# A change to a kernel

A Trainium2 kernel in raw Bass. Each change is traced through the code before it is run; then its result is given, and at the end why.

## The inputs

From the reference program:

~~~python
D_MODEL = 1024
BATCH = 1
SEQ = 1024
DEPTH = 1
DEC_BATCH = 8
DEC_SEQ = 4
PAST_LEN = 4096
PAGE_SIZE = 128
D_MIX = D_MODEL
HG_WIDTH = D_MIX // 2
HG_HEADS = 4
HG_DK = HG_WIDTH // HG_HEADS
HG_DV = HG_DK
HG_CHUNK = 64
NSA_WIDTH = D_MIX - HG_WIDTH
NSA_HEADS = 8
NSA_DK = NSA_WIDTH // NSA_HEADS
NSA_KV_HEADS = 2
NSA_GROUP = NSA_HEADS // NSA_KV_HEADS
CMP_STRIDE = 16
CMP_BLOCK = 32
CMP_PARTS = CMP_BLOCK // CMP_STRIDE
CMP_HIDDEN = 4 * NSA_DK
SLC_BLOCK = 64
SLC_TOPK = 16
WINDOW = 512
WIN_QBLOCK = 128
SLC_QBLOCK = 16
N_KV_SLOTS = 4
D_FF = 2816
CONV_W = 3
EPS = 1e-6
COL_KV = N_KV_SLOTS * NSA_KV_HEADS * NSA_DK
COL_WIN = 2 * NSA_KV_HEADS * NSA_DK
COL_GATE = 3 * NSA_HEADS
SPLITS = (HG_WIDTH, HG_WIDTH, HG_WIDTH, HG_WIDTH, NSA_WIDTH, COL_KV, COL_WIN, COL_GATE)
D_IN = 4 * HG_WIDTH + NSA_WIDTH + COL_KV + COL_WIN + COL_GATE
kernel_name = "hgrn2_nsa_convffn_hybrid_step"
_drawn_inputs = setup_inputs
def setup_inputs(seed: int = 0) -> dict:
    key = jax.random.key(seed)
    ks = jax.random.split(key, 24)
    f32 = jnp.float32
    nrm = lambda k, shape, scale=1.0: scale * jax.random.normal(k, shape, f32)
    n_pages = PAST_LEN // PAGE_SIZE
    n_used = DEC_BATCH * n_pages
    n_pool = n_used + n_used // 4
    win_len = min(WINDOW, PAST_LEN)
    page_table = jax.random.permutation(ks[3], n_pool)[:n_used].reshape(DEC_BATCH, n_pages).astype(jnp.int32)
    return {
        "x_prompt": nrm(ks[0], (BATCH, SEQ, D_MODEL)),
        "x_sample": nrm(ks[1], (DEC_BATCH, DEC_SEQ, D_MODEL)),
        "cache_nsa_kv": nrm(ks[2], (DEPTH, n_pool, PAGE_SIZE, N_KV_SLOTS, NSA_KV_HEADS, NSA_DK)),
        "cache_win_kv": nrm(ks[4], (DEPTH, DEC_BATCH, win_len, 2, NSA_KV_HEADS, NSA_DK)),
        "state_hgrn": nrm(ks[5], (DEPTH, DEC_BATCH, HG_HEADS, HG_DK, HG_DV), 0.3),
        "state_ffn_conv": nrm(ks[6], (DEPTH, DEC_BATCH, CONV_W - 1, D_FF)),
        "page_table": page_table,
        "norm1": 1.0 + nrm(ks[7], (DEPTH, D_MODEL), 0.05),
        "w_in": nrm(ks[8], (DEPTH, D_MODEL, D_IN), D_MODEL ** -0.5),
        "hg_lb_logits": nrm(ks[9], (DEPTH + 1, HG_WIDTH)),
        "hg_norm": 1.0 + nrm(ks[10], (DEPTH, HG_WIDTH), 0.05),
        "cmp_pe": nrm(ks[11], (DEPTH, 2, CMP_PARTS, CMP_STRIDE, NSA_DK), 0.5),
        "cmp_w1": nrm(ks[12], (DEPTH, 2, CMP_PARTS, CMP_STRIDE, NSA_DK, CMP_HIDDEN), (CMP_BLOCK * NSA_DK) ** -0.5),
        "cmp_w2": nrm(ks[13], (DEPTH, 2, CMP_HIDDEN, NSA_DK), CMP_HIDDEN ** -0.5),
        "w_out": nrm(ks[14], (DEPTH, D_MIX, D_MODEL), D_MIX ** -0.5),
        "norm2": 1.0 + nrm(ks[15], (DEPTH, D_MODEL), 0.05),
        "w_gate": nrm(ks[16], (DEPTH, D_MODEL, D_FF), D_MODEL ** -0.5),
        "w_val": nrm(ks[17], (DEPTH, D_MODEL, D_FF), D_MODEL ** -0.5),
        "conv_w": nrm(ks[18], (DEPTH, CONV_W, D_FF), CONV_W ** -0.5),
        "conv_b": nrm(ks[19], (DEPTH, D_FF), 0.02),
        "w_down": nrm(ks[20], (DEPTH, D_FF, D_MODEL), D_FF ** -0.5),
        "norm_f": 1.0 + nrm(ks[21], (D_MODEL,), 0.05),
    }
def setup_inputs(seed=0):
    import zlib
    import numpy as np
    out = dict(_drawn_inputs(seed))
    spreads = {}
    factors = {'conv_b': 5.743}
    for name, (base, spread) in spreads.items():
        noise = np.random.default_rng([zlib.crc32(name.encode()), seed]).standard_normal(out[name].shape)
        drawn = base * np.exp(spread * noise) if base else spread * noise
        out[name] = jnp.asarray(drawn.astype(out[name].dtype))
    for name, factor in factors.items():
        out[name] = (out[name] * factor).astype(out[name].dtype)
    return out
~~~

## The kernel

This version passes the check below. Parts that the changes do not touch are left out, as marked.

~~~python
from contextlib import ExitStack
import concourse.bass as bass
from concourse import mybir
F32 = mybir.dt.float32
F32R = mybir.dt.float32r
I32 = mybir.dt.int32
U32 = mybir.dt.uint32
ALU = mybir.AluOpType
ACT = mybir.ActivationFunctionType
AX = mybir.AxisListType
P = 128
D = 1024
KD = D // P
T = 1024
DB, DS = 8, 4
# ... lines 16 to 19 left out
HH = 4
# ... lines 21 to 39 left out
class Steps:
    def __init__(self, eng, sem, base=0):
        self.eng, self.sem, self.base, self.n = eng, sem, base, 0
    def __call__(self, ins):
        self.n += 1
        ins.then_inc(self.sem, 1)
        self.eng.wait_ge(self.sem, self.base + self.n)
def shape_constants():
# ... lines 48 to 50 left out
    levels = [(s // (2 * h) == t // (2 * h)) & (s % (2 * h) < h) & (t % (2 * h) >= h) for h in HALVES if h < 32] + [s == t]
    c["c_hmask"] = np.stack(levels, 1).astype(np.float32)
    at = np.arange(P + DT)
# ... lines 54 to 75 left out
def project_in(nc, io, keep, scratch, consts_sb):
# ... lines 77 to 98 left out
    with ExitStack() as ctx:
        sb = lambda name, shape, dt=F32: ctx.enter_context(nc.sbuf_tensor(name, shape, dt))
        sem = lambda name: counted(ctx.enter_context(nc.semaphore(name)), consts_sb["used"][1])
# ... lines 102 to 111 left out
        part = sb("part", [P, 16])
# ... lines 113 to 149 left out
        def evacuate(eng, u, kind, g, a, n0, nw, copy, gate=None, lows=None):
            eng.wait_ge(unit_ready, u + 1)
# ... lines 152 to 159 left out
            else:
                j = u - first_tm
                if j >= 4:
                    eng.wait_ge(stored[j % 4], 16 * (j // 4))
# ... lines 164 to 169 left out
        def evacuated(eng, u):
            for v in (u - 1, u):
                eng.wait_ge(kept[on_act[v]], nth[v])
# ... lines 173 to 187 left out
        def _(sp):
# ... lines 189 to 202 left out
            sp.dma_start(part[:], io["c_part"]).then_inc(page_in, 16)
# ... lines 204 to 445 left out
HALVES = (64, 32, 16, 8, 4, 2, 1)
def prompt_attention(nc, io, keep, scratch, consts_sb):
# ... lines 448 to 460 left out
        for kind, qt in [(CMP, 0)] + [(kind, qt) for qt in range(NQ) for kind in (SLC, WND)]:
# ... lines 462 to 477 left out
    NU = len(units)
# ... lines 479 to 498 left out
    with ExitStack() as ctx:
        sb = lambda name, shape, dt=F32: ctx.enter_context(nc.sbuf_tensor("a4_" + name, shape, dt))
        sem = lambda name: ctx.enter_context(nc.semaphore("p4_" + name))
# ... lines 502 to 516 left out
        half = sb("half", [P, 512])
# ... lines 518 to 527 left out
        t_ready, h_ready, l_ready, pv_ready = (sem(n) for n in ("t_ready", "h_ready", "l_ready", "pv_ready"))
# ... lines 529 to 533 left out
        def fill_released(eng, f):
            u = fill_unit[f]
            b = f - u.fill0
            if u.kind == CMP:
                eng.wait_ge(cs_ready, u.fills * u.g + b + 1)
            else:
                eng.wait_ge(e_ready, u.head0 + (b + 1) * u.per)
# ... lines 541 to 601 left out
        def _(act):
# ... lines 603 to 614 left out
            def probabilities(u, b):
# ... lines 616 to 621 left out
                if b == 0 and u.dense >= 4:
                    v = dense[u.dense - 4]
                    act.wait_ge(t_ready, v.group0 + len(v.blocks))
# ... lines 625 to 628 left out
            def high_of(u, k):
                G = u.group0 + k
                act.wait_ge(t_ready, G + 1)
# ... lines 632 to 669 left out
        def _(dve):
# ... lines 671 to 688 left out
            def maximum(u, b):
# ... lines 690 to 707 left out
                nc.vector.tensor_reduce(dst, src, AX.X, ALU.max, negate=True).then_inc(max_ready, 1)
# ... lines 709 to 722 left out
            def rest_of(u, k):
# ... lines 724 to 727 left out
                nc.vector.tensor_tensor(lo, src, hi.bitcast(F32), ALU.subtract).then_inc(l_ready, 1)
# ... lines 729 to 756 left out
        def _(pe):
# ... lines 758 to 764 left out
            def scores(u, b):
# ... lines 766 to 790 left out
            def turn(u, k):
                G = u.group0 + k
                if G >= 3:
                    pe.wait_ge(l_ready, G - 2)
# ... lines 795 to 807 left out
                last.then_inc(t_ready, 1)
            def values(u, k):
# ... lines 810 to 812 left out
                pe.wait_ge(l_ready, G + 1)
# ... lines 814 to 851 left out
def project_out(nc, io, keep, scratch, consts_sb):
    ident, hf = consts_sb["ident"], keep["hf"]
    with ExitStack() as ctx:
        sb = lambda name, shape: ctx.enter_context(nc.sbuf_tensor("a5_" + name, shape, F32))
        sem = lambda name: ctx.enter_context(nc.semaphore("p5_" + name))
# ... lines 857 to 865 left out
        py = [ctx.enter_context(nc.psum_tensor(f"py{i}", [P, 512], F32)) for i in range(4)]
# ... lines 867 to 878 left out
        scaled = sem("scaled")
        quarter, BH, BL = keep["quarter"], keep["BH"], keep["BL"]
        rs = keep["hg_ss"]
        NF = FF // P
# ... lines 883 to 890 left out
        def arrived(eng, t):
            if t < FRONT:
                eng.wait_ge(soft[f"p5_front_in{t}"], 48)
            else:
                eng.wait_ge(o_in[ring(t)], 48 * ((t - FRONT) // 3 + 1) - (16 if t == NT - 1 else 0))
# ... lines 896 to 919 left out
        def _(pool):
            def normalize(t):
# ... lines 922 to 924 left out
                nc.gpsimd.tensor_tensor(x, x, rs[0:r, t, :].unsqueeze(2).to_broadcast([r, HH, P]), ALU.mult).then_inc(scaled, 1)
# ... lines 926 to 1082 left out
        def _(pe):
            def turn_o(t):
                r = rows_of(t)
                pe.wait_ge(scaled, t + 1)
# ... lines 1087 to 1133 left out
def feed_forward(nc, io, keep, scratch, consts_sb):
    ident = consts_sb["ident"]
    NF = FF // P
# ... lines 1137 to 1157 left out
    LAST = NF - 1
# ... lines 1159 to 1202 left out
    with ExitStack() as ctx:
        sb = lambda name, shape, dt=F32: ctx.enter_context(nc.sbuf_tensor("a6_" + name, shape, dt))
        sem = lambda name: ctx.enter_context(nc.semaphore("p6_" + name))
# ... lines 1206 to 1221 left out
        S = sb("S", [P, 2, 4, P])
# ... lines 1223 to 1250 left out
        (nf_in, sum_ready, ms_ready, root_ready, root_step, scaled, out_ready, act_out, t_out) = (sem(n) for n in (
# ... lines 1252 to 1288 left out
        def released(eng, n):
            u, g = n // NGR, n % NGR
            if g < NGR - 1:
                eng.wait_ge(g_used, (NGR - 1) * u + g + 1)
            else:
                eng.wait_ge(d_ready, 4 * u + 4)
# ... lines 1295 to 1300 left out
        def _(sp):
# ... lines 1302 to 1322 left out
            def last_front_out():
                for c, r in ((1, M5), (0, M3)):
                    sp.wait_ge(multiplied, multiplied_at[LAST, r, 0])
                    sp.wait_ge(added, added_at[LAST, M4, 0])
# ... lines 1327 to 1355 left out
            sp.wait_ge(L_ready, all_split(LAST))
            sp.wait_ge(c_ready, NF)
            weights_in(B11, (0, 1))
            sp.wait_ge(product, done_at[LAST, M3, 0])
# ... lines 1360 to 1398 left out
        def _(pool):
# ... lines 1400 to 1404 left out
            def rows_in(half):
                if half == 0:
                    pool.wait_ge(T_ready, sums_of(4, NGR - 1))
                    parts = [(wd12, 0, 0, 4)]
                else:
                    pool.wait_ge(wdL_ready, 6 * NGR)
                    parts = [(wd11a, 0, 0, 2), (wd11b, 0, 2, 2)]
# ... lines 1412 to 1445 left out
        def _(act):
# ... lines 1447 to 1459 left out
            def split(items):
                for what, *x in items:
                    (high_of_w if what == "w" else high_of_b)(*x)
# ... lines 1463 to 1481 left out
            def high_w(n):
                u, g = n // NGR, n % NGR
                if n < 3:
                    act.wait_ge(product, done_at[LAST, M3, 0] if n < 2 else len(order))
# ... lines 1486 to 1500 left out
            def results(u):
                for o in range(4):
                    act.wait_ge(d_ready, 4 * u + o + 1)
                    nc.scalar.copy(yT[:, (C21, C11)[u], o, 0:HW], acc(u, o, 0))
                    nc.scalar.copy(yT[:, (C21, C11)[u], o, HW:TH], acc(u, o, 1)).then_inc(u_kept, 1)
# ... lines 1506 to 1511 left out
            def squares(block, t, part=None):
                half, c = block in (C21, C22), block in (C12, C22)
                n, at = SUBS[t][1], y_at[(block, t) if part is None else (block, t, part)]
                act.wait_ge(y_ready, at)
                if at > 1:
                    act.wait_ge(ss_ready, at - 1)
                else:
                    act.wait_ge(ss_clear, 1)
                a, b = (0, 512) if part is None else ((0, 3 * P), (3 * P, 4 * P))[part]
                i = 2 * part if part else int(c)
                nc.scalar.activation(junk[0:n, a:b], y_rows(half, t)[:, 512 * c + a:512 * c + b], ACT.Square,
                                     accum_out=ss[0:n, 5 * half + t, i:i + 1]).then_inc(ss_ready, 1)
# ... lines 1524 to 1572 left out
            act.wait_ge(scaled, 5)
# ... lines 1574 to 1584 left out
        def _(dve):
# ... lines 1586 to 1615 left out
            def split(items):
                for what, *x in items:
                    {"w": low_of_w, "b": low_of_b, "less": block_difference, "third": third_sum, "fourth": fourth_sum,
                     "sums": weight_sums}[what](*x)
# ... lines 1620 to 1706 left out
            def results(u):
                for o in range(4):
                    dve.wait_ge(d_ready, 4 * u + o + 1)
                    if u < 4:
                        dve.wait_ge(u_kept, o + 1)
                    else:
                        dve.wait_ge(u_added, {4: 4, 5: 0}[u] + o + 1)
                    out, more = {2: (C22, C21), 3: (C12, C21), 4: (C12, C12), 5: (C22, C22)}[u]
                    if u == 5:
                        result(u, o, 0, C21, C21)
                        result(u, o, 1, C21, C21)
                    result(u, o, 0, out, more)
                    result(u, o, 1, out, more).then_inc(u_added, 1)
# ... lines 1720 to 1733 left out
            def means(step, a, b, squared):
                dve.wait_ge(ss_ready, squared)
                nc.vector.tensor_reduce(ms[:, a:b], ss[:, a:b, :], AX.X, ALU.add).then_inc(sum_ready, 1)
# ... lines 1737 to 1747 left out
            def times_norm(t):
                y = y_rows(1, t)[:, 512:D]
                dve.wait_ge(ss_ready, y_at[C22, t])
                nc.vector.tensor_tensor(y, y, normf[0:SUBS[t][1], 512:D], ALU.mult).then_inc(scaled, 1)
# ... lines 1752 to 1826 left out
        def _(pe):
# ... lines 1828 to 1886 left out
            def bank_free(u, o):
                if u == 0:
                    pe.wait_ge(*((kept, kept_at[LAST - 1, M4, 1]) if o == 0 else (added, len(by_dve))))
# ... lines 1890 to 1948 left out
def select(nc, io, keep, scratch, consts_sb):
    ident = consts_sb["ident"]
    z = scratch["z_tok"]
    NS = 8
# ... lines 1953 to 1955 left out
    with ExitStack() as ctx:
        sb = lambda name, shape, dt=F32: ctx.enter_context(nc.sbuf_tensor("a5_" + name, shape, dt))
        sem = lambda name: counted(ctx.enter_context(nc.semaphore("p7_" + name)), consts_sb["used"][7])
# ... lines 1959 to 2021 left out
        c_step, c_max, c_exp, c_done, pc_turned, pc_step, pc_kept, imp_ready, k_step, sel_ready, exp_ready = (sem(n) for n in (
# ... lines 2023 to 2158 left out
        def _(dve):
# ... lines 2160 to 2181 left out
            def fold(G):
                dve.wait_ge(pc_turned, G + 1)
                pcs(nc.vector.tensor_copy(PcT[:, G].rearrange("p t r -> p (t r)"), misc[:, 0:256]))
                nc.vector.tensor_reduce(PcS[:].rearrange("p t q -> p (t q)"), PcT[:, G].rearrange("p t (q r) -> p (t q) r", r=R), AX.X, ALU.add).then_inc(pc_kept, 1)
# ... lines 2186 to 2194 left out
            def masked(G):
                dve.wait_ge(exp_ready, G + 1)
# ... lines 2197 to 2280 left out
            nc.vector.tensor_reduce(coef[:].rearrange("p a k g -> p (a k g)"), gprod[:].rearrange("p a (k r) -> p (a k) r", r=R), AX.X, ALU.add).then_inc(g_kept, 1)
# ... lines 2282 to 2304 left out
        def _(pe):
# ... lines 2306 to 2342 left out
            def expand(G):
                pe.wait_ge(sel_ready, G + 1)
                nc.tensor.matmul(misc[:, 320:384], rowsum[:], sel[:], start=True, stop=True).then_inc(exp_ready, 1)
# ... lines 2346 to 2448 left out
def compress_and_scan(nc, io, keep, scratch, consts_sb):
# ... lines 2450 to 2452 left out
    NS = 8
    NU = DB + 1
# ... lines 2455 to 2457 left out
    NN = HH * NH1
    NL = len(HALVES)
    with ExitStack() as ctx:
        sb = lambda name, shape, dt=F32: ctx.enter_context(nc.sbuf_tensor("a3_" + name, shape, dt))
        sem = lambda name: counted(ctx.enter_context(nc.semaphore("p3_" + name)), consts_sb["used"][3])
        X, XP = keep["X"], keep["XP"]
# ... lines 2464 to 2476 left out
        raws = [sb("raw", [P, 512])[:], prow[:].rearrange("p k n -> p (k n)")]
# ... lines 2478 to 2493 left out
        KEt = sb("KEt", [P, 2, P])
# ... lines 2495 to 2500 stand in the diff
        S = sb("S", [P, 2, P])
# ... lines 2502 to 2515 left out
        row_ready, row_kept, bias_ready, bias_kept, q_ready = (sem(n) for n in ("row_ready", "row_kept", "bias_ready", "bias_kept", "q_ready"))
# ... lines 2517 to 2523 stand in the diff
        s_ready, s_kept, c_ready, c_kept = (sem(n) for n in ("s_ready", "s_kept", "c_ready", "c_kept"))
# ... lines 2525 to 2536 left out
        sub_ready, exp_ready, w_ready, a_done, post_step, a_kept = (sem(n) for n in (
            "sub_ready", "exp_ready", "w_ready", "a_done", "post_step", "a_kept"))
        b_done, o_kept, s_ready2, sq_ready, sc_step, o_ready, vs_ready = (sem(n) for n in (
            "b_done", "o_kept", "s_ready2", "sq_ready", "sc_step", "o_ready", "vs_ready"))
# ... lines 2541 to 2543 left out
        LAST = NS * NU
        PAIRS = NS * DB
        NSC = PAIRS // 2
        def split(at, g, a):
            s4 = pt[:].rearrange("p (h a n) -> p h a n", h=2, a=2)[DK * g:DK * g + DK]
            return s4[:, :, a, :] if at < PAIRS else s4[:, 0, a, 0:NCP]
        def part_of(x, at, g, a):
            if at >= PAIRS:
# ... lines 2552 to 2557 stand in the diff
        def halves(x, h):
            return x.rearrange("p (b t) -> p b t", t=2 * h)
        def levels(n):
            return [(l, half) for l, half in enumerate(HALVES) if unit(n)[1] < NC or 2 * half <= DS]
        def decode(n):
            return unit(n)[1] == NC
        def turn_free(eng, at, kind):
            if kind == 0 and 1 <= at <= PAIRS:
                eng.wait_ge(kt_ready, at)
# ... lines 2567 to 2573 stand in the diff
            for kind in range(3):
                eng.wait_ge(t_ready[kind], j + 1)
            eng.wait_ge(v_out[j % SLOTS], 16 * (j // SLOTS + 1))
        def states(n):
            return sum(unit(i)[1] < NC for i in range(n + 1))
        @block.gpsimd
        def _(pool):
            def differences(n):
                h, k, r, _ = unit(n)
                pool.wait_ge(hg_in[n % 4], 48 * (n // 4 + 1))
                if n >= 2:
                    pool.wait_ge(a_done, n - 1)
                a = akq[:, n % 4, 0, 0:r]
                for l, half in levels(n):
                    x, w = halves(a, half), halves(W[:, n % 2, l, 0:r], half)
                    mid = x[:, :, half - 1:half].to_broadcast([P, r // (2 * half), half])
                    nc.gpsimd.tensor_tensor(w[:, :, 0:half], mid, x[:, :, 0:half], ALU.subtract)
                    nc.gpsimd.tensor_tensor(w[:, :, half:], x[:, :, half:], mid, ALU.subtract)
                e = DS if decode(n) else P
                x = a.rearrange("p (b t) -> p b t", t=e)
                nc.gpsimd.tensor_tensor(KE[:, n % 2, 0:r].rearrange("p (b t) -> p b t", t=e), x[:, :, e - 1:e].to_broadcast([P, r // e, e]), x,
                                        ALU.subtract).then_inc(sub_ready, 1)
                if decode(n):
                    if h >= 1:
                        pool.wait_ge(d_done, 2 * h)
                    nc.gpsimd.tensor_tensor(vsel[:], vin[0:DT, n % 4].unsqueeze(1).to_broadcast([DT, DB, P]),
                                            rowsel[:].unsqueeze(2).to_broadcast([DT, DB, P]), ALU.mult).then_inc(vs_ready, 1)
            def scaled(n):
                h, k, r, _ = unit(n)
                g, o = gin[0:r, n % 4], ob[0:r, n % 3]
                pool.wait_ge(sq_ready, n + 1)
                step = Steps(pool, sc_step, n)
                step(nc.gpsimd.tensor_tensor(g, g, normw[0:r, h * P:(h + 1) * P], ALU.mult))
                nc.gpsimd.tensor_tensor(o, o, g, ALU.mult).then_inc(o_ready, 1)
            def gather(j):
# ... lines 2609 to 2612 left out
                for half in range(2):
                    i = 8 * half + j % NS
                    nc.gpsimd.indirect_dma_start(X[:, j % SLOTS, half].rearrange("p t n -> p (t n)"), None, cache,
                                                 bass.IndirectOffsetOnAxis(ap=idx[:, j // NS, i:i + 1], axis=0)).then_inc(x_in[j % SLOTS], 16)
# ... lines 2617 to 2619 left out
            differences(0)
            differences(1)
            pool.wait_ge(hc_in, 64)
            for at in range(LAST):
# ... lines 2624 to 2635 stand in the diff
            def chunk_in(n):
                h, k, r, t0 = unit(n)
# ... lines 2638 to 2663 left out
            def prompt_rows(s):
                sp.wait_ge(mm_ready[0], PAIRS - NS + s + 1)
# ... lines 2666 to 2684 left out
            def third_values():
                sp.wait_ge(mm_ready[1], PAIRS + 4)
                for i in range(SLOTS):
                    sp.wait_ge(v_out[i], 16 * (PAIRS // SLOTS))
                sp.dma_start(keep["room2"][:], scratch["v_s"][0, 2]).then_inc(consts_sb["soft"]["p7_v_in2"], 16)
            def first_values(c):
                sp.wait_ge(mm_ready[1], (PAIRS + 6, LAST)[c])
                sp.dma_start(keep["V7"][c][:], scratch["v_s"][0, c]).then_inc(consts_sb["soft"][f"p7_v_in{c}"], 16)
            def first_blocks():
                sp.wait_ge(s_ready, PAIRS)
# ... lines 2695 to 2697 left out
            def scores(n):
                sp.wait_ge(s_added, n + 1)
                sp.dma_start(scratch["s_x"][n // 4, 2 * (n % 4):2 * (n % 4) + 2].rearrange("s r x -> (s r) x"), sx[:, n % 2, :]).then_inc(s_out2[n % 2], 16)
# ... lines 2701 to 2718 left out
            for at in range(LAST):
# ... lines 2720 to 2726 left out
                if at + 1 < PAIRS:
                    values(at + 1)
                if PAIRS - NS < at <= PAIRS:
                    prompt_rows(at - PAIRS + NS - 1)
                if at == PAIRS + 1:
                    first_scores()
                    first_blocks()
                if at == PAIRS + 2:
                    second_scores()
                if at == PAIRS + 6:
                    third_values()
                if at == PAIRS + 7:
# ... lines 2739 to 2745 stand in the diff
                    if decode(n) and n // NH1 + 1 < HH:
# ... lines 2747 to 2754 stand in the diff
            for i in range(2):
                sp.wait_ge(s_out2[i], 16 * (NSC // 2))
            sp.wait_ge(c_out, 16 * DB)
            for i in range(SLOTS):
                sp.wait_ge(v_out[i], 16 * (PAIRS // SLOTS))
            for i in range(3):
                sp.wait_ge(o_out[i], 16 * len(range(i, NN, 3)))
# ... lines 2762 to 2765 left out
        def _(act):
            flat = lambda x, s: x[:, s].rearrange("p k q h -> p (k q h)")
            def exponentials(n):
                r = unit(n)[2]
                act.wait_ge(sub_ready, n + 1)
                if n >= 2:
                    act.wait_ge(o_kept, n - 1)
                    act.wait_ge(s_ready2, states(n - 2))
                    if decode(n - 2):
                        act.wait_ge(d_kept, 2 * ((n - 2) // NH1) + 2)
                ls = levels(n)
                w = W[:, n % 2, ls[0][0]:NL, 0:r]
# ... lines 2778 to 2783 stand in the diff
                nc.scalar.activation(osq[0:r], ob[0:r, n % 3], ACT.Square, accum_out=keep["hg_ss"][0:r, n % NH1, n // NH1:n // NH1 + 1]).then_inc(sq_ready, 1)
            def keep_taps(u):
                act.wait_ge(mm_ready[0], NS * u + NS)
                if u >= 1:
                    act.wait_ge(c_ready, 2 * (u - 1) + 1)
                for m in range(2):
                    nc.scalar.copy(hs[:, 0, m].rearrange("p g n -> p (g n)"), taps[m][:]).then_inc(taps_kept, 1)
            def prompt_hidden_rows(k):
                act.wait_ge(mm_ready[k], LAST)
                nc.scalar.copy(prow[:, k, :], (taps, plain)[k][0][:, 0:256]).then_inc(rows_kept, 1)
            def hidden(u, k):
                if u == 0:
                    act.wait_ge(bias_kept, 1)
                if k == 0:
                    act.wait_ge(even_ready, 2 * u + 2)
                else:
                    act.wait_ge(mm_ready[1], NS * u + NS)
                    if u >= 1:
                        act.wait_ge(c_ready, 2 * (u - 1) + 2)
                for m in range(2):
                    x = hs[:, k, m].rearrange("p g n -> p (g n)")
                    last = nc.scalar.activation(x, x if k == 0 else plain[m][:], ACT.Silu, bias=bias[:, 2 * k + m:2 * k + m + 1])
                last.then_inc(hs_ready[k], 1)
# ... lines 2807 to 2819 left out
                nc.scalar.copy(sxl[:], st[64:P, :]).then_inc(s_kept, 1)
            def raw_copy(at, k):
# ... lines 2822 to 2835 stand in the diff
                    nc.scalar.copy(XH[:, at % 2, k, :], raws[k]).then_inc(h_ready[k], 1)
                    return
                for g, a in parts:
                    last = nc.scalar.copy(part_of(XH[:, at % 2, k, :], at, g, a), split(at, g, a))
# ... lines 2840 to 2843 left out
            def keys_high(at):
                act.wait_ge(t_ready[2], at + 1)
# ... lines 2846 to 2858 stand in the diff
                    high_part(at, 1)
                if at < PAIRS:
                    high_sum(at)
                    keys_high(at)
# ... lines 2863 to 2865 left out
            for s in range(SPLIT, NS):
# ... lines 2867 to 2871 left out
            keys_high(0)
            nc.scalar.copy(ws[:, 1:NS, 0, :], keep["wsum"][:, 1:NS, :]).then_inc(wsH_ready, 1)
# ... lines 2874 to 2906 stand in the diff
                    last.then_inc(qa_step, 1)
                    dve.wait_ge(qa_step, n // NH1 + 1)
                    last = nc.vector.tensor_tensor(QAm[:], QA[:, n % 2, 0:r].unsqueeze(1).to_broadcast([P, DB, DT]), tokb[:], ALU.mult)
                last.then_inc(w_ready, 1)
            posts = Steps(dve, post_step)
            def pairs(n):
                dve.wait_ge(a_done, n + 1)
                if decode(n):
                    nc.vector.tensor_copy(KEtd[:], hg[0:DT, P:2 * P])
                    posts(nc.vector.tensor_tensor(prod[0:DT, 0:3, :], hg[0:DT, 0:96].rearrange("p (l t) -> p l t", l=3), hmask[0:DT, 3:6, :], ALU.mult))
                    nc.vector.tensor_reduce(attTd[:], prod[0:DT, 0:3, :].rearrange("p l t -> p t l"), AX.X, ALU.add).then_inc(a_kept, 1)
                    return
                t = attT[:, n % 2, :]
                posts(nc.vector.tensor_tensor(prod[:], hg[:, 0:192].rearrange("p (l t) -> p l t", l=6), hmask[:], ALU.mult))
                nc.vector.tensor_copy(t[0:64, 64:P], hg[0:64, 192 + 64:192 + P])
# ... lines 2922 to 2931 stand in the diff
                if n >= 3:
                    dve.wait_ge(o_out[n % 3], 16 * (n // 3))
                at = 256 if decode(n) else 0
                nc.vector.tensor_copy(ob[0:r, n % 3], hg[0:r, at:at + P]).then_inc(o_kept, 1)
                if k == 0:
                    if h >= 2:
                        dve.wait_ge(s_out, 16 * (h - 1))
                    nc.vector.tensor_copy(S[:, h % 2, :], hg[:, P:2 * P]).then_inc(s_ready2, 1)
                elif k < NC:
                    s = S[:, h % 2, :]
                    nc.vector.scalar_tensor_tensor(s, s, EA[:, n % 2, P - 1:P], hg[:, P:2 * P], ALU.mult, ALU.add).then_inc(s_ready2, 1)
            def decoded(n, half):
                h = n // NH1
                dve.wait_ge(d_done, 2 * h + half + 1)
                for b in range(4 * half, 4 * half + 4):
                    last = nc.vector.scalar_tensor_tensor(S0[:, b, :], S0[:, b, :], EA[:, n % 2, DS * b + DS - 1:DS * b + DS],
                                                          hg[:, P * (b % 4):P * (b % 4) + P], ALU.mult, ALU.add)
                last.then_inc(d_kept, 1)
            def keep_blocks(u):
# ... lines 2951 to 2955 left out
                if u >= 1:
# ... lines 2957 to 2962 stand in the diff
                    for g, a in parts:
                        high = part_of(XH[:, at % 2, k, :], at, g, a)
                        last = nc.vector.tensor_tensor(part_of(XL[:, at % 2, k, :], at, g, a), split(at, g, a), high.bitcast(F32), ALU.subtract)
                    last.then_inc(l_ready[k], 1)
                elif k == 1:
                    nc.vector.tensor_tensor(XL[:, at % 2, 1, :], raws[1], XH[:, at % 2, 1, :].bitcast(F32), ALU.subtract).then_inc(l_ready[1], 1)
# ... lines 2969 to 2971 left out
            def low_sum(at):
                dve.wait_ge(sumH_ready, at + 1)
                nc.vector.tensor_tensor(SL[:, at % 2, :], raw[:, 0:256], SH[:, at % 2, :].bitcast(F32), ALU.subtract).then_inc(l_ready[0], 1)
# ... lines 2975 to 2989 left out
            def block_maxima(G, at):
                dve.wait_ge((sx_in0, sx_in1)[G], 64)
                x = keep[f"room{G}"][:, 0:PAST].rearrange("p (sah j c) -> p j sah c", j=64, c=2)
                nc.vector.tensor_reduce(keep["bm"][:, G, at], x[:, at], AX.XY, ALU.max)
            def queries(u):
                if u >= 2:
                    dve.wait_ge(s_ready, NS * (u - 1))
                nc.vector.tensor_copy(qpS[:, u % 2, 32:64], qblk[:, u, :])
# ... lines 2998 to 3003 stand in the diff
                nc.vector.tensor_tensor(flat(w1L, s), flat(w1, s), flat(w1H, s).bitcast(F32), ALU.subtract).then_inc(w1L_ready, 1)
            nc.vector.memset(attT[:], 0.0)
# ... lines 3006 to 3013 left out
            low_taps(slice(0, 1), 1)
            keys(0)
            low_taps(slice(1, NS), 2)
# ... lines 3017 to 3025 left out
            for u in range(2):
# ... lines 3027 to 3037 stand in the diff
                    keep_blocks(u - 1)
                if s == NS - 1 and u < DB:
                    join_taps(u)
                if at + 1 < LAST:
                    low_part(at + 1, 1)
                if at + 1 < PAIRS:
                    low_sum(at + 1)
# ... lines 3045 to 3070 stand in the diff
                block_maxima(G, slice(48, 64))
            keep_blocks(DB)
        @block.tensor
        def _(pe):
            def turn(at, kind):
                if at >= LAST or (kind == 2 and at >= PAIRS):
                    return
                if kind == 0 and at < PAIRS:
                    pe.wait_ge(x_in[at % SLOTS], 32 * (at // SLOTS + 1))
                elif kind == 0:
                    pe.wait_ge(xp_in[at % 4], 16 * ((at - PAIRS) // 4 + 1))
                turn_free(pe, at, kind)
                if at >= PAIRS:
                    for a in range(2):
                        last = nc.tensor.transpose(pt[:, P * a:P * a + NCP], XP[0:NCP, at - PAIRS, a, P * kind:P * kind + P], ident[0:NCP, 0:NCP])
# ... lines 3086 to 3090 left out
                last.then_inc(t_ready[kind], 1)
# ... lines 3092 to 3101 left out
            def project_first(at):
                u, s = at // NS, at % NS
                pe.wait_ge(l_ready[0], at + 1)
# ... lines 3105 to 3128 left out
            def project_second(at, m):
                u, s = at // NS, at % NS
                pe.wait_ge(l_ready[1], at + 1)
                if u >= 1 and s == 0:
                    pe.wait_ge(hs_ready[1], u)
                if u == DB:
                    if m == 1:
                        project_prompt(at, 1)
                    return
                begins, ends = s == 0, s == NS - 1
                rows = slice(m * P, m * P + P)
                out = plain[m][:].rearrange("p (g h n) -> p h g n", g=NG, h=2)
                for q, h, c in ((0, 0, 0), (0, 1, 256), (1, 0, 256), (1, 1, 1)):
                    for part, (w, x) in three(w1H[:, s, 1, q, rows], w1L[:, s, 1, q, rows], XH[:, at % 2, 1, c:c + 256], XL[:, at % 2, 1, c:c + 256]):
                        last = nc.tensor.matmul(out[:, h], w, x, start=(begins and q + h + part == 0), stop=(ends and q + h == 2 and part == 2),
                                                skip_group_check=True)
                if m == 1:
                    last.then_inc(mm_ready[1], 1)
# ... lines 3147 to 3205 left out
            def levels_in(n):
# ... lines 3207 to 3209 left out
                else:
                    pe.wait_ge(o_kept, n)
                    pe.wait_ge(s_ready2, states(n - 1))
# ... lines 3213 to 3223 left out
            def wide_products(n):
                w = W[:, n % 2]
                levels_in(n)
                nc.tensor.matmul(hg[0:64, 192 + 64:192 + P], w[:, 0, 0:64], w[:, 0, 64:P], start=True, stop=True)
                for b in range(2):
                    c = 64 * b
                    nc.tensor.matmul(hg[c:c + 32, 192 + c + 32:192 + c + 64], w[:, 1, c:c + 32], w[:, 1, c + 32:c + 64], start=True, stop=True)
            def small_products(n, levels):
                w = W[:, n % 2]
                k, q = akq[:, n % 4, 2], akq[:, n % 4, 1]
                for i in levels:
                    for b in range(4):
                        x = slice(32 * b, 32 * b + 32)
                        left, right = (k[:, x], q[:, x]) if i == 5 else (w[:, 2 + i, x], w[:, 2 + i, x])
                        nc.tensor.matmul(hg[x, 32 * i:32 * i + 32], left, right, start=True, stop=True)
            def turn_keys(n):
                nc.tensor.transpose(hg[:, 320:448], KE[:, n % 2, :], ident[:]).then_inc(a_done, 1)
            def outputs(n):
# ... lines 3242 to 3247 stand in the diff
                    nc.tensor.matmul(out, attTd[:], v, start=True, stop=False)
                    for b in range(DB):
# ... lines 3250 to 3252 left out
                nc.tensor.matmul(hg[:, 0:P], attT[:, n % 2, :], v, start=True, stop=(c == 0))
# ... lines 3254 to 3268 left out
            for at in range(LAST):
                u, s = at // NS, at % NS
                n = at // 2
                turn(at + 1, 0)
                project_first(at)
                if u >= 1 and s == 4:
# ... lines 3275 to 3289 stand in the diff
                    small_products(n, (4, 5) if n >= 1 else range(6))
                    turn_keys(n)
                elif at % 2 == 0:
                    decode_products(n)
                elif decode(n):
# ... lines 3295 to 3297 left out
                if decode(n):
                    if at % 2 == 0:
                        outputs(n)
                    else:
                        if at == LAST - 1:
# ... lines 3303 to 3306 left out
def hybrid_step(nc, io):
    with ExitStack() as ctx:
        sb = lambda name, shape: ctx.enter_context(nc.sbuf_tensor(name, shape, F32))
# ... lines 3310 to 3333 left out
        with ExitStack() as mid:
# ... lines 3335 to 3340 left out
            with ExitStack() as later:
# ... lines 3342 to 3345 left out
                keep["X"] = later.enter_context(nc.sbuf_tensor("X", [P, 4, 2, 2, 512], F32))
                later.enter_context(nc.sbuf_tensor("behind_X", [P, 16], F32))
# ... lines 3348 to 3350 left out
                with ExitStack() as raw:
                    keep["XP"] = raw.enter_context(nc.sbuf_tensor("XP", [P, 8, 2, 256], F32))
# ... lines 3353 to 3466 left out
~~~

## The check

Each version is built for the chip and then run in the instruction-level simulator with its race detector on. The run must end, and the outputs must be finite and agree with the reference within bounds. A version can fail by a data race, a semaphore race, a deadlock, NaN or inf, wrong values, a read of memory that it has not written, or a refusal by the build. The simulator fills memory that was never written with NaN and refuses most reads of bytes that still belong to an earlier tile.

## Change 1, to the kernel above

~~~diff
--- before.py
+++ after.py
@@ -2495,6 +2495,7 @@
         hmask = sb("hmask", [P, 6, 32])
         prod = sb("prod", [P, 6, 32])
         attT = sb("attT", [P, 2, P])
+        diag = sb("diag", [P, 32])
         attTd = sb("attTd", [DT, DT])
         KEtd = sb("KEtd", [DT, P])
         vsel = sb("vsel", [DT, DB, P])
@@ -2517,7 +2518,8 @@
         w1H_ready, w1L_ready, wsH_ready, ws_ready = sem("w1H_ready"), sem("w1L_ready"), sem("wsH_ready"), sem("ws_ready")
         t_ready = [sem(f"t_ready{i}") for i in range(3)]
         low0_ready, sum_ready, sumH_ready = (sem(n) for n in ("low0_ready", "sum_ready", "sumH_ready"))
-        raw_ready = [sem("raw_ready0"), sem("raw_ready1")]
+        raw_ready, upper_ready = [sem("raw_ready0"), sem("raw_ready1")], sem("upper_ready")
+        diag_kept = sem("diag_kept")
         h_ready, l_ready, mm_ready = ([sem(f"{n}{k}") for k in range(2)] for n in ("h_ready", "l_ready", "mm_ready"))
         kt_ready, taps_kept, both_step, even_ready = (sem(n) for n in ("kt_ready", "taps_kept", "both_step", "even_ready"))
         kh_ready, qp_ready = sem("kh_ready"), sem("qp_ready")
@@ -2552,6 +2554,10 @@
                 return x[DK * a:DK * a + DK, NCP * g:NCP * g + NCP]
             return x[DK * a:DK * a + DK, :].rearrange("p (h g n) -> p h g n", h=2, g=NG)[:, :, g, :]
         parts = [(g, a) for g in range(NG) for a in range(2)]
+        def raw_whole(eng, at, k):
+            eng.wait_ge(raw_ready[k], at + 1)
+            if k == 0:
+                eng.wait_ge(upper_ready, at + 1)
         def unit(n):
             h, k = n // NH1, n % NH1
             return h, k, (DT if k == NC else P), (T if k == NC else k * P)
@@ -2567,7 +2573,7 @@
             elif kind == 0 and at > PAIRS:
                 eng.wait_ge(l_ready[1], at)
             elif kind and at < PAIRS:
-                eng.wait_ge(raw_ready[kind - 1], at + 1)
+                raw_whole(eng, at, kind - 1)
             elif kind == 1:
                 eng.wait_ge(l_ready[0], at + 1)
         def slot_free(eng, j):
@@ -2624,12 +2630,13 @@
                 if at + 3 < PAIRS:
                     gather(at + 3)
                 if at % 2 == 0:
-                    if at >= 2:
-                        scaled(at // 2 - 1)
                     if 2 <= at <= PAIRS:
                         add_scores(at // 2 - 1)
-                elif (at + 3) // 2 < NN:
-                    differences((at + 3) // 2)
+                    continue
+                if at >= 2:
+                    scaled(at // 2 - 1)
+                if at // 2 + 2 < NN:
+                    differences(at // 2 + 2)
             scaled(NN - 1)
         @block.sync
         def _(sp):
@@ -2739,7 +2746,9 @@
                     first_values(0)
                 if u >= 1 and s == 5:
                     blocks_out(u - 1)
-                if at % 2 == 0 and at >= 2:
+                if at % 2 == 0 and 2 <= at <= PAIRS:
+                    scores(at // 2 - 1)
+                if at % 2 == 1 and at >= 2:
                     n = at // 2 - 1
                     out(n)
                     states_out(n)
@@ -2747,8 +2756,6 @@
                         state_in(n // NH1 + 1)
                     if at // 2 + 3 < NN:
                         chunk_in(at // 2 + 3)
-                    if at <= PAIRS:
-                        scores(n)
             first_values(1)
             out(NN - 1)
             states_out(NN - 1)
@@ -2778,6 +2785,14 @@
                 nc.scalar.activation(w, w, ACT.Exp)
                 nc.scalar.activation(EA[:, n % 2, 0:r], akq[:, n % 4, 0, 0:r], ACT.Exp)
                 nc.scalar.activation(KE[:, n % 2, 0:r], KE[:, n % 2, 0:r], ACT.Exp).then_inc(exp_ready, 1)
+            def diagonals(n):
+                if decode(n):
+                    return
+                act.wait_ge(a_kept, n + 1)
+                for b in range(4):
+                    x = slice(32 * b, 32 * b + 32)
+                    last = nc.scalar.copy(attT[x, n % 2, x], diag[x, :])
+                last.then_inc(diag_kept, 1)
             def squares(n):
                 r = unit(n)[2]
                 act.wait_ge(o_kept, n + 1)
@@ -2822,14 +2837,14 @@
                 act.wait_ge(t_ready[k], at + 1)
                 if at >= 1:
                     act.wait_ge(l_ready[k], at)
-                for g, a in parts:
+                for g, a in parts[0:2] if k == 0 else parts:
                     last = nc.scalar.copy(part_of(raws[k], at, g, a), split(at, g, a))
                 last.then_inc(raw_ready[k], 1)
             def high_part(at, k):
                 if at >= PAIRS:
                     act.wait_ge(t_ready[k], at + 1)
                 else:
-                    act.wait_ge(raw_ready[k], at + 1)
+                    raw_whole(act, at, k)
                 if at >= 2:
                     act.wait_ge(mm_ready[k], at - 1)
                 if at < PAIRS:
@@ -2846,13 +2861,12 @@
                 if at >= 1:
                     act.wait_ge(s_ready, at)
                 nc.scalar.copy(KTH[:], pt[:]).then_inc(kh_ready, 1)
-            def high_parts(at, between=None):
+            def first_half(at):
                 if at < PAIRS:
                     raw_copy(at, 0)
                 if at < LAST:
                     high_part(at, 0)
-                if between:
-                    between()
+            def second_half(at):
                 if at < PAIRS:
                     raw_copy(at, 1)
                 if at < LAST:
@@ -2874,33 +2888,42 @@
             exponentials(0)
             for at in range(LAST):
                 u, s = at // NS, at % NS
+                first_half(at + 1)
+                if u >= 1 and s == 0:
+                    hidden(u - 1, 1)
                 if at % 2 == 0 and 2 <= at <= PAIRS:
                     keep_scores(at // 2 - 1)
-                high_parts(at + 1, (lambda: keep_taps(u)) if s == NS - 1 and u < DB else None)
-                if s == NS - 1:
-                    for k in range(2):
-                        if u < DB:
-                            hidden(u, k)
-                        else:
-                            prompt_hidden_rows(k)
-                if at % 2 == 0 and at // 2 + 1 < NN:
+                if s == NS - 1 and u < DB:
+                    keep_taps(u)
+                if at % 2 == 1 and at // 2 + 1 < NN:
                     exponentials(at // 2 + 1)
+                second_half(at + 1)
+                if u >= 1 and s == 0:
+                    hidden(u - 1, 0)
                 if at % 2 == 1:
-                    squares(at // 2)
+                    diagonals(at // 2)
+                elif at >= 2:
+                    squares(at // 2 - 1)
+            for k in range(2):
+                prompt_hidden_rows(k)
+            squares(NN - 1)
             for k in range(2):
                 hidden_prompt(k)
         @block.vector
         def _(dve):
             forget(dve, consts_sb["used"][1])
             flat = lambda x, s: x[:, s].rearrange("p k q h -> p (k q h)")
-            def weigh(n):
+            def weigh(n, part):
                 r = unit(n)[2]
                 k, q = akq[:, n % 4, 2, 0:r], akq[:, n % 4, 1, 0:r]
-                dve.wait_ge(exp_ready, n + 1)
-                for l, half in levels(n):
+                if part == 0:
+                    dve.wait_ge(exp_ready, n + 1)
+                for l, half in levels(n)[4 * part:4 + 4 * part]:
                     w = halves(W[:, n % 2, l, 0:r], half)
                     nc.vector.tensor_tensor(w[:, :, 0:half], w[:, :, 0:half], halves(k, half)[:, :, 0:half], ALU.mult)
                     nc.vector.tensor_tensor(w[:, :, half:], w[:, :, half:], halves(q, half)[:, :, half:], ALU.mult)
+                if part == 0:
+                    return
                 nc.vector.tensor_tensor(KE[:, n % 2, 0:r], KE[:, n % 2, 0:r], k, ALU.mult)
                 last = nc.vector.tensor_tensor(QA[:, n % 2, 0:r], EA[:, n % 2, 0:r], q, ALU.mult)
                 if decode(n):
@@ -2922,10 +2945,9 @@
                 for b in range(2):
                     nc.vector.tensor_copy(t[64 * b:64 * b + 32, 64 * b + 32:64 * b + 64], hg[64 * b:64 * b + 32, 192 + 64 * b + 32:192 + 64 * b + 64])
                 nc.vector.tensor_copy(KEt[:, n % 2, :], hg[:, 320:448])
-                for b in range(4):
-                    r = slice(32 * b, 32 * b + 32)
-                    last = nc.vector.tensor_reduce(t[r, r], prod[r].rearrange("p l t -> p t l"), AX.X, ALU.add)
-                last.then_inc(a_kept, 1)
+                if n >= 1:
+                    dve.wait_ge(diag_kept, states(n - 1))
+                nc.vector.tensor_reduce(diag[:], prod[:].rearrange("p l t -> p t l"), AX.X, ALU.add).then_inc(a_kept, 1)
             def results(n):
                 h, k, r, _ = unit(n)
                 dve.wait_ge(b_done, n + 1)
@@ -2957,6 +2979,15 @@
                     dve.wait_ge(c_out, 16 * u)
                 nc.vector.tensor_copy(kvc[:], st[:]).then_inc(c_kept, 1)
             lows, boths = Steps(dve, low0_ready), Steps(dve, both_step)
+            def upper_copy(at):
+                if at >= PAIRS:
+                    return
+                dve.wait_ge(t_ready[0], at + 1)
+                if at >= 1:
+                    dve.wait_ge(l_ready[0], at)
+                for g, a in parts[2:4]:
+                    last = nc.vector.tensor_copy(part_of(raws[0], at, g, a), split(at, g, a))
+                last.then_inc(upper_ready, 1)
             def low_part(at, k):
                 dve.wait_ge(h_ready[k], at + 1)
                 if at >= PAIRS:
@@ -2998,6 +3029,7 @@
                 nc.vector.tensor_copy(qpH[:, u % 2, 32:64], qblk[:, u, :]).then_inc(qp_ready, 1)
                 dve.wait_ge(qp_ready, 2 * u + 1)
                 nc.vector.tensor_tensor(qpS[:, u % 2, 96:128], qblk[:, u, :], qpH[:, u % 2, 32:64].bitcast(F32), ALU.subtract).then_inc(qp_ready, 1)
+            upper_copy(0)
             low_part(0, 0)
             for s in range(SPLIT, NS):
                 dve.wait_ge(w1H_ready, s - SPLIT + 1)
@@ -3027,11 +3059,19 @@
                 queries(u)
             dve.wait_ge(bias_ready, 1)
             nc.vector.tensor_copy(bias[:], hg[:, 0:8].rearrange("p (c x) -> p c x", x=2)[:, :, 0]).then_inc(bias_kept, 1)
-            weigh(0)
+            weigh(0, 0)
             dve.wait_ge(hc_in, 64)
             for at in range(LAST):
                 u, s = at // NS, at % NS
                 n = at // 2
+                if at + 1 < LAST:
+                    upper_copy(at + 1)
+                if at % 2 == 0:
+                    if n >= 1 and not decode(n - 1):
+                        results(n - 1)
+                    weigh(n, 1)
+                elif not decode(n):
+                    pairs(n)
                 if at + 1 < LAST:
                     low_part(at + 1, 0)
                 if u >= 1 and s == 4:
@@ -3045,26 +3085,20 @@
                     keys(at + 1)
                 if 1 <= u < DB - 1 and s == 1:
                     queries(u + 1)
-                if at % 2 == 0:
+                if at % 2 == 0 and decode(n):
                     pairs(n)
                     if at == LAST - 2:
                         block_maxima(0, slice(16, 32))
                         for i in range(2):
                             block_maxima(1, slice(16 * i, 16 * i + 16))
-                    if decode(n):
-                        results(n)
-                else:
-                    if decode(n):
-                        for half in range(2):
-                            if at == LAST - 1:
-                                block_maxima(half, slice(32, 48))
-                            decoded(n, half)
-                        if n + 1 < NN:
-                            weigh(n + 1)
-                    else:
-                        if n + 1 < NN:
-                            weigh(n + 1)
-                        results(n)
+                    results(n)
+                elif decode(n):
+                    for half in range(2):
+                        if at == LAST - 1:
+                            block_maxima(half, slice(32, 48))
+                        decoded(n, half)
+                if at % 2 == 1 and n + 1 < NN:
+                    weigh(n + 1, 0)
                 if at == LAST - 3:
                     block_maxima(0, slice(0, 16))
             for G in range(2):
@@ -3242,6 +3276,7 @@
                 h, c, r, _ = unit(n)
                 v = vin[0:r, n % 4]
                 pe.wait_ge(a_kept, n + 1)
+                pe.wait_ge(diag_kept, states(n))
                 if decode(n):
                     out = hg[0:DT, 256:384]
                     pe.wait_ge(s0_in, 16 * (h + 1))
@@ -3275,15 +3310,15 @@
                     blocks(u - 1)
                 turn(at + 1, 1)
                 chunk = at % 2 == 0 and not decode(n)
-                if chunk and n >= 1:
-                    wide_products(n)
-                    small_products(n, (0, 1))
                 project_second(at, 0)
                 score(at)
                 turn(at + 1, 2)
                 if chunk and n >= 1:
+                    wide_products(n)
+                    small_products(n, (0, 1))
+                project_second(at, 1)
+                if chunk and n >= 1:
                     small_products(n, (2, 3))
-                project_second(at, 1)
                 if chunk:
                     if n == 0:
                         wide_products(n)
~~~

### Trace

1. Hunks in order.
 - SBUF `diag` [P, 32] F32 is added, 128 bytes a partition.
 - Semaphores `upper_ready` and `diag_kept` are added.
 - `raw_whole` waits `raw_ready[k]`, plus `upper_ready` for k = 0. `turn_free` and `high_part` use it.
 - Pool: `scaled` moves to odd `at`; the `differences` index is rewritten.
 - SP: `scores` stays even; `out`, `states_out`, `state_in` and `chunk_in` go to odd.
 - ACT: new `diagonals`; `raw_copy` k = 0 copies only `parts[0:2]`; `high_parts` is split; `hidden`, `keep_taps`, `exponentials` and `squares` move.
 - DVE: `weigh` has two parts, `pairs` reduces into `diag`, `upper_copy` is new, and `results` and `pairs` move.
 - PE: `outputs` waits `diag_kept`; the products of bank `hg` move later.

2. Do the index rewrites drop a trip? `NU` = 9, `NS` = 8, so `LAST` = 72 and `PAIRS` = 64. T/P gives NC = 8 and NH1 = 9, so NN = 36.
 - Pool odd `at` 3..71 gives `scaled(0..34)`, and `scaled(NN - 1)` follows the loop.
 - `differences(at // 2 + 2)` at 1, 3 gives 2, 3, the same as `(at + 3) // 2`.
 - SP `out` covers 0..34 plus 35. `scores` at 2..64 gives 0..31, matching NSC = 32.
 - ACT `squares` at 2..70 gives 0..34, then 35.
 - No trip is lost.

3. Does `weigh` cover every level once? A prompt chunk has seven levels: `[0:4]` gives four and `[4:8]` three. A decode unit has halves 2 and 1, both in part 0. Part 1 runs at every even `at`, and its last instruction increments `w_ready` once per n. `weigh(0, 0)` is before the loop and `weigh(0, 1)` at at = 0. Part 1 also reads EA and KE, covered by the `exp_ready` wait in part 0 on the same engine.

4. Is the split copy of `pt` a bank collision? `split` takes partitions `DK * g:DK * g + DK`. `parts[0:2]` is g = 0, partitions 0..63, read by ACT. `parts[2:4]` is g = 1, partitions 64..127, read by DVE. The quadrants are 0, 1 against 2, 3. The Trainium skill's PSUM page says collisions are per bank and 32-partition quadrant, so these reads may overlap. The PE write of kind 1 waits `raw_whole(eng, at, 0)`, which is both `raw_ready[0]` and `upper_ready` at at + 1. DVE may read PSUM and write fp32 in SBUF, so the operand is legal.

5. Can raw[0] be overwritten or read too early? `upper_copy(at)` waits `l_ready[0]` at `at`, which `low_sum(at - 1)` raises. That instruction waited `sumH_ready`, so ACT's read of the sum is done, and `low_part` had waited `h_ready[0]`, so `high_part`'s read is done too. The destinations for g = 0 and g = 1 are different columns of `part_of`. The later DVE read in `low_part` follows `h_ready[0]`, which ACT gives only after `upper_ready`. The DVE lines 2969 to 2971 are left out, but they come after that same wait. For at = 0, `upper_copy(0)` stands before `low_part(0, 0)`. For at >= PAIRS neither the copy nor its wait exists.

6. Is `diag` right? Before, each 32-row block of `prod` was reduced into `t[r, r]`. Now the same reduction goes to `diag[:]`, [128, 32], and ACT copies rows 32b to `attT[x, n % 2, x]`. The `posts(...)` wait still stands between writing `prod` and reducing it. ACT reads after `a_kept` n + 1; decode units raise `a_kept` too, so the count holds. DVE overwrites `diag` after `diag_kept` >= `states(n - 1)`, the number of prompt chunks before n. At n = 9, with 8 a decode unit, the value is 8, and eight increments exist. PE waits `states(n)`, 9 there. At n = 8 the wait is 8 and asks for nothing that never comes.

7. May ACT write attT[n % 2] while PE reads chunk n - 2? `a_kept` n + 1 follows `a_done` n + 1, raised by a PE instruction after `outputs(n - 2)`, and the TensorE page states matmuls complete in program order. The DVE copies go to off-diagonal blocks, disjoint from ACT's.

8. Is there a cycle through `diagonals`? Take at = 3, n = 1.
 - PE issues turn(4, 0), project_first(3), turn(4, 1), project_second(3, 0), score(3), turn(4, 2), then the trailing block; the prompt call of `outputs` lies in left-out lines after it.
 - ACT: first_half(4) needs t_ready[0] = 5 and upper_ready = 5. exponentials(2) needs o_kept 1, from results(0) at at = 2, and sub_ready 3, from pool at = 1. second_half(4) needs turns 1 and 2 and score(3). diagonals(1) needs a_kept 2.
 - DVE: upper_copy(4), then pairs(1) needing a_done 2 from PE at = 2 and diag_kept 1 from ACT at = 1. It ends with weigh(2, 0) on exp_ready 3.
 - Nothing waits on outputs(1) before at = 4. No cycle.

9. Even trip, at = 4, n = 2. DVE runs upper_copy(5), then results(1) on b_done 2, then weigh(2, 1). PE reaches wide_products(2) after turn(5, 2), with o_kept 2 and w_ready to come from DVE. DVE's earlier waits need only turn(5, 0) and outputs(1). ACT squares(1) waits o_kept 2. Pool scaled(1) at at = 5 waits sq_ready 2, and SP out(1) follows. results(4) at at = 10 needs out(1): already issued at 5. Closed.

10. Decode trip n = 8, at = 16, 17. results(7), weigh(8, 1), then pairs(8) and results(8) in the even trip; decoded(8, 0..1), then weigh(9, 0) in the odd one. At 18 the guard `not decode(n - 1)` skips a second results(8). exponentials(9) at 17 waits o_kept 8, from results(7). exponentials(10) at 19 waits d_kept 2 from at 17. The last pair, n = 35, runs the same way, with results(34) at at = 70.

11. Buffers reused. chunk_in(n + 3) at odd 2n + 1 replaces slot (n - 1) % 4 after out(n - 1), whose line waits are left out; the move makes it later, so it loosens nothing. QA[n % 2] is written after results(n - 1) waited b_done n, past outputs(n - 2). For n = 9 that wait was in results(8). EA is guarded by `s_ready2` in `exponentials`. `hg` products still go behind `levels_in`.

12. Moved `hidden`. At at = 8, ACT hidden(0, 1) waits bias_kept and mm_ready[1] 8, both earlier. PE project_second(8, 0) waits hs_ready[1] 1 before overwriting `plain`; ACT before it needs only turn(9, 0) and upper_copy(9). hidden(0, 0) needs even_ready 2 from join_taps(0) at DVE at = 7, which needs keep_taps(0), now before exponentials. blocks(0) comes at at = 12. At at = 64 hidden(7, k) still runs. prompt_hidden_rows after the loop needs mm_ready at LAST, and squares(35) after it holds back only the pool tail through sq_ready.

13. PE reorder: project_second(at, 1) now stands between small products. Its bank is `plain`, and each `hg` product is a closed single-matmul group, so the `first_mm` clearing harms no open sum.

14. The two semaphores and 128 bytes cannot be totalled, because allocations are left out. ACT's prologue before `keys_high(0)` is partly unseen too; nothing printed shows it calling `high_parts`.

15. Weighing: no fault was found. The riskiest access is DVE's read of `pt` beside ACT's, closed by the g split into separate quadrants and by `raw_whole` before the next transpose; next is ACT's write of `attT`, closed by `pe.wait_ge(diag_kept, states(n))`. The forecast is that the version passes.

Verdict before the run: it passes the check (chance of passing: 84 in 100).

### Result

The version failed with a data race.

~~~text
RaceCondition: Single-core race (core 0)
WRITE(a3_osq) without proper synchronization with prior op WRITE(a3_osq) which is Activation instruction #1227, but this WRITE is only synchronized with Activation instructions through #1226.
Prior Instruction I-7652 : ACT Activation wait:S[p3_o_kept]>=35 out=[dt.float32@a3_osq_set:[[128, 128], [1, 128]], dt.float32@hg_ss_set+31:[[36, 128], [1, 1]]] in=[dt.float32@a3_ob_set+128:[[384, 128], [1, 128]], 0, 1, 0] func=ActivationFunctionType.Square  update:S[p3_sq_ready]++1
Current Instruction I-7658 : ACT Activation wait:S[p3_o_kept]>=36 out=[dt.float32@a3_osq_set:[[128, 32], [1, 128]], dt.float32@hg_ss_set+35:[[36, 32], [1, 1]]] in=[dt.float32@a3_ob_set+256:[[384, 32], [1, 128]], 0, 1, 0] func=ActivationFunctionType.Square  update:S[p3_sq_ready]++1
~~~

## Trying a fix

The message names two ACT writes of `osq`: the prior one waits `o_kept` 35, so it is `squares(34)`, and the current one waits 36, `squares(35)`. Change 1 puts `squares(34)` last in trip 70, after `second_half(71)`, and `squares(35)` after the loop. Trip 71 gives ACT nothing to write: `diagonals(35)` returns, and 36 < NN fails. Before, `high_parts(71)` followed `squares(34)`, and DVE's `low_part(71, 1)` waited its `h_ready` before `results(35)` raised `o_kept`. The new place of `squares(NN - 1)` and `squares(at // 2 - 1)` lost that chain. A repair can show ACT that the prior square completed. Its own `sq_ready`, at n before square n, does so; waiting inside `squares` covers every pair without moving work back.

~~~diff
--- before.py
+++ after.py
@@ -2796,4 +2796,6 @@
             def squares(n):
                 r = unit(n)[2]
+                if n >= 1:
+                    act.wait_ge(sq_ready, n)
                 act.wait_ge(o_kept, n + 1)
                 nc.scalar.activation(osq[0:r], ob[0:r, n % 3], ACT.Square, accum_out=keep["hg_ss"][0:r, n % NH1, n // NH1:n // NH1 + 1]).then_inc(sq_ready, 1)
~~~

Square n raises `sq_ready` once, so exactly n increments precede square n in ACT's own order. The wait cannot deadlock, and for n = 35 it counts `squares(34)`. The increment that it does not count comes after the wait, so no semaphore race arises. No memory or semaphore is added. What remains is a second fault hidden behind this late one, in the tail or in left-out lines; the race came near the end, which favours passing. Chance of passing: 82 in 100.

The patched version passed the check.

The run confirms that the own-engine wait removes the reported race and that no second fault shows; the patched version was not run on a chip. It cures the reported race by adding a real order; as no printed line reads `osq`, it likely changes no output on a chip. One sentence of the try needs correcting: the place of `squares(NN - 1)` did not lose the chain, since it follows `prompt_hidden_rows` both before and after the change. The move of `squares(34)` behind `second_half(71)` alone lost it. For earlier pairs of squares the wait is redundant, because the halves between them already supply a chain. It gives up only the freedom of two successive squares to overlap. A second `osq` buffer indexed by n % 2 would be another place to mend.

## Why change 1 failed

The deciding rule, taken from the message, is that the checker wants a write on ACT ordered by a semaphore chain or an explicit drain behind an earlier ACT write to the same bytes, though both are on one engine. Before the change, a later increment by ACT, awaited on DVE, carried that completion.

On a chip only the checker likely objects (not run): ScalarE's queue is strict FIFO per the Trainium skill's PSUM page, no printed line reads `osq`, and the `hg_ss` elements differ. FIFO order alone is not taken here as proof of completed writes, but the overlapped bytes are unread in print.

The trace in hindsight. Step 12 fell short at "squares(35) after it holds back only the pool tail". It looked at who waits on `squares(35)`, never at what it writes. Step 2 had already placed `squares` at 70 and then after the loop, but only counted calls.

No step treated `osq[0:r]` as a shared destination. It has no `n % 2` index, unlike W, KE, QA and `attT`, so each pair of calls is a write after write on one engine. Step 15 then named `pt` and `attT` as the riskiest accesses and forecast a pass, which was wrong.

For an earlier decode unit such as 8, `squares(8)` at at = 18 follows `first_half(19)`, whose waits on DVE supply the link; only the tail lacks it.

To carry over. When a change moves an instruction that writes reused bytes, or a wait or an increment between two such writes, trace for each consecutive pair, the first and the last included, which semaphore chain carries the first write's completion to the second. Between two ACT writes of the same bytes, ACT's own order does not satisfy this checker.
